# Six-layer network with recurrent, attention and convolution mixers and feed-forward blocks

A Trainium2 kernel in Tile, and a series of changes to it. Each change is traced through the code, then its result is given.

The kernel keeps a 256 by 1024 activation in SBUF as `self.x` and runs each layer's mixer and feed-forward blocks on it. Weights arrive as one stream: `Stream.take` loads units of 3072 columns by DMA, splits chunks of 1024 into a high and a low part on ScalarE and VectorE, and records each block's position and columns in `desc`. TensorE multiplies the split parts into PSUM tiles, and ScalarE and VectorE evacuate them. `weave` interleaves a `main` generator of projections with job generators such as `hg_pair`, `swa` or `fox`, and `unlocked`, `done` and `finished` govern the order in which their code is traced. Tile derives the semaphores from that traced order and gives each tile a slot of its tag at its first write.

## The inputs

The reference program's inputs, by name, type and shape:

~~~text
x: float32 [1, 256, 1024]
ffn1_norm: float32 [4, 1024]
ffn1_w_gu: float32 [4, 1024, 5632]
ffn1_w_down: float32 [4, 2816, 1024]
mix_norm: float32 [4, 1024]
ffn2_norm: float32 [4, 1024]
ffn2_w_gu: float32 [4, 1024, 5632]
ffn2_w_down: float32 [4, 2816, 1024]
hg_lb_logits: float32 [4, 1024]
hg_w_in: float32 [2, 1024, 5120]
hg_g_norm: float32 [2, 128]
hg_w_out: float32 [2, 1024, 1024]
na_w_in: float32 [1, 1024, 3072]
na_q_norm: float32 [1, 64]
na_k_norm: float32 [1, 64]
na_rpb: float32 [1, 16, 15, 31]
na_w_out: float32 [1, 1024, 1024]
mla_w_in: float32 [1, 1024, 1056]
mla_q_a_norm: float32 [1, 768]
mla_w_uq: float32 [1, 768, 1536]
mla_kv_a_norm: float32 [1, 256]
mla_w_ukv: float32 [1, 256, 2048]
mla_q_norm: float32 [1, 96]
mla_k_norm: float32 [1, 96]
mla_w_out: float32 [1, 1024, 1024]
rel_bias_2: float32 [32, 4]
ffn1_norm_2: float32 [2, 1024]
ffn1_w_gate_2: float32 [2, 1024, 2816]
ffn1_w_up_2: float32 [2, 1024, 2816]
ffn1_w_down_2: float32 [2, 2816, 1024]
mix_norm_2: float32 [2, 1024]
w_in_2: float32 [2, 1024, 6660]
b_forget_2: float32 [2, 4]
conf_dw_2: float32 [2, 31, 256]
conf_dw_b_2: float32 [2, 256]
conf_ln_g_2: float32 [2, 256]
conf_ln_b_2: float32 [2, 256]
conf_w_out_2: float32 [2, 256, 1024]
sc_conv_2: float32 [2, 3, 256]
sc_w_out_2: float32 [2, 256, 1024]
swa_q_norm_2: float32 [2, 64]
swa_k_norm_2: float32 [2, 64]
swa_sink_2: float32 [2, 4]
swa_w_o_2: float32 [2, 256, 1024]
fox_q_norm_2: float32 [2, 64]
fox_k_norm_2: float32 [2, 64]
fox_w_o_2: float32 [2, 256, 1024]
w_out_2: float32 [2, 1024, 1024]
ffn2_norm_2: float32 [2, 1024]
ffn2_w_gate_2: float32 [2, 1024, 2816]
ffn2_w_up_2: float32 [2, 1024, 2816]
ffn2_w_down_2: float32 [2, 2816, 1024]
~~~

## The kernel

This version passes the check below. Parts that the changes do not touch are left out, as marked.

~~~python
from contextlib import ExitStack
import numpy as np
import concourse.bass as bass
import concourse.tile as tile
from concourse import mybir
F32 = mybir.dt.float32
F32R = mybir.dt.float32r
U32 = mybir.dt.uint32
AF = mybir.ActivationFunctionType
ALU = mybir.AluOpType
AX = mybir.AxisListType
PSUM = bass.MemoryType.PSUM
P = 128
T = 256
D = 1024
FF = 2816
UNIT = 3072
CH = 1024
NEG = -1e30
HG_LAG, HG_RATE, HG_PRI = 3, 3, 300
NA_LAG, NA_RATE = 3, 1
MLA_LAG, MLA_RATE = 3, 1
CONV_Y = 1
BR_LAG, BR_RATE = 2, 3
BR_ORDER = ((1, 0), (1, 1), (2, 0), (2, 1), (3, 0), (0, 0), (3, 1), (0, 1))
def _fm(v):
    v = np.asarray(v)
    return v.reshape(-1, P).T
def _rep(v):
    v = np.asarray(v).reshape(1, -1)
    return np.broadcast_to(v, (P, v.shape[1]))
def _params():
# ... lines 33 to 37 left out
    for l in range(2):
# ... lines 39 to 47 left out
        for nm in ("swa_q", "swa_k", "fox_q", "fox_k"):
            p.append(((nm, l), 1, lambda i, l=l, nm=nm: _fm(np.tile(i[nm + "_norm_2"][l], 2))))
# ... lines 50 to 52 left out
    p.append(("na_q", 1, lambda i: _fm(np.tile(i["na_q_norm"][0], 2))))
    p.append(("na_k", 1, lambda i: _fm(np.tile(i["na_k_norm"][0], 2))))
# ... lines 55 to 64 left out
_PCOL = {}
# ... lines 66 to 69 left out
NPAR = _n
_CCOL = {}
# ... lines 72 to 75 left out
NCST = _cn
# ... lines 77 to 125 left out
def _ap(t, off, dims):
    a = t if isinstance(t, bass.AP) else t[:]
    return bass.AP(a.tensor, a.offset + off, [list(a.ap[0])] + [list(d) for d in dims])
class Stream:
    def __init__(self, tc, w, raw, hl):
# ... lines 131 to 133 left out
    def _unit(self, u):
        if u not in self.rawt:
            t = self.raw.tile([P, UNIT], F32, name="raw")
            step = CH if u < 2 else UNIT
            for o in range(0, UNIT, step):
                self.nc.sync.dma_start(out=t[:, o:o + step], in_=self.w[u, :, o:o + step])
            self.rawt[u] = t
        return self.rawt[u]
    def _split(self, c):
        u, o = divmod(c * CH, UNIT)
        if c in self.H or u >= self.w.shape[0]:
            return
        r = self._unit(u)
        H = self.hl.tile([P, CH], F32R, name="wH")
        L = self.hl.tile([P, CH], F32R, name="wL")
        self.nc.scalar.activation(H, r[:, o:o + CH], AF.Copy)
        self.nc.vector.tensor_tensor(L, r[:, o:o + CH], H[:].bitcast(F32), ALU.subtract)
        self.H[c], self.L[c] = H, L
    def take(self, cols, k):
        n = sum(x[3] for x in cols)
        c, o = divmod(self.pos, CH)
        if o + n > CH:
            c, o = c + 1, 0
            self.pos = c * CH
        for a in range(3):
            self._split(c + a)
        self.desc.append((self.pos, cols, k))
        self.pos += n
        return self.H[c][:, o:o + n], self.L[c][:, o:o + n]
class Pairs:
    def __init__(self, tiles):
        self.tiles = tiles
# ... lines 166 to 168 left out
class Net:
    def __init__(self, tc, es, w, x, par, cst, lev, nab, swb):
        self.tc, self.nc = tc, tc.nc
        nc = self.nc
        pool = lambda n, b, **k: es.enter_context(tc.tile_pool(name=n, bufs=b, **k))
# ... lines 174 to 176 left out
        self.x = self.cp.tile([P, 2, D], F32, name="x")
        xs = x.rearrange("(t p) d -> p t d", p=P)
        self.XH = self.cp.tile([P, 8, T], F32R, name="XH")
        self.XL = self.cp.tile([P, 8, T], F32R, name="XL")
        self.par = self.cp.tile([P, NPAR], F32, name="par")
        self.cst = self.cp.tile([P, NCST], F32, name="cstt")
# ... lines 183 to 190 left out
        self.mh = self.cp.tile([P, 32], F32, name="mh")
# ... lines 192 to 200 left out
    def rsqrt(self, s, n, scale, eps=1e-6):
        nc, sm = self.nc, self.sm
        v = sm.tile([P, 32], F32, name="rv")[:, :n]
        y = sm.tile([P, 32], F32, name="ry")[:, :n]
        w = sm.tile([P, 32], F32, name="rw")[:, :n]
# ... lines 206 to 210 left out
        o = sm.tile([P, 32], F32, name="ro")[:, :n]
        nc.vector.tensor_tensor(o, y, w, ALU.mult)
        return o
    def split(self, H, L, ps, scale=None):
        nc = self.nc
        if scale is None:
            nc.scalar.activation(H, ps, AF.Copy)
            nc.vector.tensor_tensor(L, ps, H.bitcast(F32), ALU.subtract)
        else:
            nc.scalar.activation(H, ps, AF.Copy, scale=scale)
            nc.vector.scalar_tensor_tensor(L, ps, scale, H.bitcast(F32), ALU.mult, ALU.subtract)
    def tr(self, out, in_):
        self.nc.tensor.transpose(out, in_, self.idn)
    def split_x(self, c, gain, tpp):
        tp = tpp.tile([P, 512], F32, name="tp")
# ... lines 226 to 228 left out
    def stats(self, sp, jb=1):
        nc = self.nc
        ss = self.sm.tile([P, 2], F32, name="ss")
        for t in range(2):
            j = sp.tile([P, D], F32, name="junk", bufs=jb)
            nc.scalar.activation(j, self.x[:, t], AF.Square, accum_out=ss[:, t:t + 1])
        return self.rsqrt(ss, 2, 1.0 / D)
    def proj_g(self, XH, XL, nk, cols, mm, evac):
        n = sum(c[3] for c in cols)
        ps = [mm.tile([P, 512], F32, name="mm")[:, :n] for _ in range(2)]
        for k in range(nk):
            H, L = self.st.take(cols, k)
            self.mm3(ps, XH, XL, k, H, L, k == 0, k == nk - 1)
            if k < nk - 1:
                yield
        evac(ps)
        yield
    def weave(self, main, jobs, lag, rate, pri=0):
        self.unlocked = self.finished = 0
        active, nxt, alive = [], 0, True
        while alive or active or nxt < len(jobs):
            if nxt < min(len(jobs), self.unlocked) and (not active or active[-1][1] >= lag):
                active.append([jobs[nxt], 0])
                nxt += 1
            for a in list(active):
                a[1] += 1
                with self.tc.high_priority(offset=pri):
                    over = next(a[0], StopIteration) is StopIteration
                if over:
                    active.remove(a)
                    self.finished += 1
            for _ in range(rate if active else 1):
                if alive and next(main, StopIteration) is StopIteration:
                    alive = False
    def mm3(self, ps, XH, XL, k, H, L, start, stop):
# ... lines 264 to 269 left out
    def residual(self, ps, n, scale, gain, tpp):
        nc = self.nc
        for t in range(2):
            xs = self.x[:, t, n * 512:(n + 1) * 512]
            if scale is None:
                nc.vector.tensor_tensor(xs, ps[t], xs, ALU.add)
            else:
                nc.vector.scalar_tensor_tensor(xs, ps[t], scale, xs, ALU.mult, ALU.add)
            if gain is None:
                nc.sync.dma_start(out=self.out[t * P:(t + 1) * P, n * 512:(n + 1) * 512], in_=xs)
        if gain is not None:
            for c in range(4):
                self.split_x(n * 4 + c, gain, tpp)
    def out_proj_g(self, H, L, nk, name, l, scale, gain, mm, tpp, need=lambda k: 0):
        for n in range(2):
            ps = [mm.tile([P, 512], F32, name="mm") for _ in range(2)]
            for k in range(nk):
                while self.finished < need(k):
                    yield
                wH, wL = self.st.take([(name, l, n * 512, 512)], k)
                self.mm3(ps, H, L, k, wH, wL, k == 0, k == nk - 1)
                yield
            self.residual(ps, n, scale, gain, tpp)
    def out_proj2_g(self, H, L, nk, name, l, gain, mm, tpp, early, need):
        ps = [[mm.tile([P, 512], F32, name="mm") for _ in range(2)] for _ in range(2)]
# ... lines 295 to 312 left out
    def ffn(self, gcols, dname, dl, gain):
        nc, tc = self.nc, self.tc
        with ExitStack() as es:
            pool = lambda n, b, **k: es.enter_context(tc.tile_pool(name=n, bufs=b, reuse_waits="tile", **k))
# ... lines 317 to 319 left out
            hH = hp.tile([P, 22, T], F32R, name="hH")
            hL = hp.tile([P, 22, T], F32R, name="hL")
            for b in range(6):
                n = 512 if b < 5 else 256
                ps = [[mm.tile([P, 512], F32, name="mm")[:, :n] for _ in range(2)] for _ in range(2)]
                for k in range(8):
                    for gu in range(2):
                        nm, l, c0 = gcols[gu]
                        H, L = self.st.take([(nm, l, c0 + b * 512, n)], k)
                        self.mm3(ps[gu], self.XH, self.XL, k, H, L, k == 0, k == 7)
                hs = []
                for t in range(2):
                    sg = tmp.tile([P, 512], F32, name="sg")[:, :n]
                    h = tmp.tile([P, 512], F32, name="h")[:, :n]
# ... lines 334 to 339 left out
    def split_pairs(self, hs, nch, H, L, k0, tpp, scale=None):
        for c in range(0, nch, 2):
            tp = tpp.tile([P, 512], F32, name="tp")
            for i in range(2):
                for t in range(2):
                    self.tr(tp[:, (2 * i + t) * P:(2 * i + t + 1) * P], hs[t][:, (c + i) * P:(c + i + 1) * P])
            k = k0 + c
            self.split(H[:, k:k + 2].rearrange("p a b -> p (a b)"),
                       L[:, k:k + 2].rearrange("p a b -> p (a b)"), tp, scale)
    def pv(self, P_, blocks, V, vh, ot, slot, tpp, ptb, eng):
        nc = self.nc
        n = len(blocks)
        pt = tpp.tile([P, 512], F32, name="tp")
        for i in range(n):
            self.tr(pt[:, i * P:(i + 1) * P], P_[:, i * P:(i + 1) * P])
        ps = ptb.tile([P, 512], F32, name="pts")
        if eng == "act":
            nc.scalar.activation(ps[:, :n * P], pt[:, :n * P], AF.Copy)
        else:
            nc.vector.tensor_copy(ps[:, :n * P], pt[:, :n * P])
# ... lines 360 to 366 left out
    def lower_bounds(self):
        nc, cp = self.nc, self.cp
        lg = self.pc("lb", 0, 32).rearrange("p (l h) -> p l h", l=4)
        m = self.sm.tile([P, 8], F32, name="lbm")
# ... lines 371 to 373 left out
        e = self.sm.tile([P, 4, 8], F32, name="lbe")
        nc.vector.tensor_tensor(e, lg, m.unsqueeze(1).to_broadcast([P, 4, 8]), ALU.subtract)
        nc.scalar.activation(e, e, AF.Exp)
        s = self.sm.tile([P, 8], F32, name="lbs")
# ... lines 378 to 385 left out
        for l in (0, 3):
            A = cp.tile([P, 8], F32, name=f"lbA{l}")
            B = cp.tile([P, 8], F32, name=f"lbB{l}")
            N = cp.tile([P, 8], F32, name=f"lbN{l}")
            nc.vector.tensor_tensor(A, e[:, l], e[:, 0], ALU.subtract)
            nc.vector.tensor_scalar(B, A, -0.5, 0.5, ALU.mult, ALU.add)
            nc.vector.tensor_scalar(N, A, 0.5, -0.5, ALU.mult, ALU.add)
            nc.vector.tensor_tensor(A, A, B, ALU.add)
            self.lbs.append((A, B, N))
    def hgrn2(self, la, gain):
        nc, tc = self.nc, self.tc
        with ExitStack() as es:
            pool = lambda n, b, **k: es.enter_context(tc.tile_pool(name=n, bufs=b, reuse_waits="tile", **k))
# ... lines 399 to 401 left out
            lev = hp.tile([P, 7, P], U32, name="lev")
            nc.gpsimd.dma_start(out=lev, in_=self.lev_in)
            rh = self.sm.tile([P, 2], F32, name="rh")
            nc.vector.tensor_scalar(rh, r, 0.5, None, ALU.mult)
            oH = hp.tile([P, 8, T], F32R, name="oH")
            oL = hp.tile([P, 8, T], F32R, name="oL")
            W = "hg_w_in"
            got = {}
            def evac(name, func, sc):
                def f(ps):
                    g = gp.tile([P, 2, 512], F32, name=name, tag=name[:3])
                    for t in range(2):
                        nc.scalar.activation(g[:, t], ps[t], func, scale=sc[:, t:t + 1])
                    got[name] = g
                return f
            def main():
                for p in range(4):
                    c = p * T
                    yield from self.proj_g(self.XH, self.XL, 8, [(W, la, 1024 + c, T), (W, la, 2048 + c, T)], mm,
                                           evac("zfb", AF.Tanh, rh))
                    yield from self.proj_g(self.XH, self.XL, 8, [(W, la, c, T), (W, la, 3072 + c, T)], mm,
                                           evac("zqv", AF.Copy, r))
                    jobs[p] = self.hg_pair(la, p, got, got["zfb"], got["zqv"], lev, oH, oL, tpp, lv, hd)
                    self.unlocked = p + 1
                    if p % 2 == 1:
                        yield from self.proj_g(self.XH, self.XL, 8, [(W, la, 4096 + c - T, 512)], mm,
                                               evac("zg%d" % (p // 2), AF.Silu, r))
                yield from self.out_proj2_g(oH, oL, 8, "hg_w_out", la, gain, mm, tpp, 6, lambda k: k // 2 + 1)
            jobs = [None] * 4
            self.weave(main(), jobs, HG_LAG, HG_RATE, HG_PRI)
    def hg_pair(self, la, p, got, zfb, zqv, lev, oH, oL, tpp, lv, hd):
        nc = self.nc
        A_, B_, N_ = self.lbs[la]
        W = 2 * T
        F = hd.tile([P, 2, W], F32, name="F", bufs=1)
        K2 = hd.tile([P, 2, W], F32, name="K2")
        Q2 = hd.tile([P, 2, W], F32, name="Q2")
        for d in range(2):
            tz = tpp.tile([P, 512], F32, name="tp")
# ... lines 441 to 449 left out
        tq = tpp.tile([P, 512], F32, name="tp")
# ... lines 451 to 453 left out
        qT = hd.tile([P, W], F32, name="w2", bufs=4)
        nc.scalar.activation(qT, tq, AF.Copy, scale=float(P) ** -0.5)
        nc.vector.tensor_tensor(Q2, qT.unsqueeze(1).to_broadcast([P, 2, W]), F, ALU.mult)
        kd = hd.tile([P, W], F32, name="w2", bufs=4)
# ... lines 458 to 460 left out
        A = hd.tile([P, 2, 2, T], F32, name="A")
        diag = _ap(A, 0, [[2 * T, 2], [T + P, 2], [1, P]])
        ps = lv.tile([P, 512], F32, name="lv")
        for i in range(4):
            s = slice(i * P, (i + 1) * P)
            nc.tensor.matmul(ps[:, s], kd[:, s], qT[:, s], start=True, stop=True)
        nc.scalar.activation(diag, ps.rearrange("p (h i t) -> p h i t", h=2, i=2), AF.Copy)
        for j in range(7):
            m = 1 << j
            kc = hd.tile([P, W], F32, name="kc")
            nc.scalar.activation(kc.rearrange("p (n h m) -> p n h m", h=2, m=m),
                                 _ap(K2, 0, [[2 * m, W // (2 * m)], [W + m, 2], [1, m]]), AF.Copy)
            if j < 6:
                Tn = hd.tile([P, 2, nb // 2], F32, name=f"T{j}")
                nc.gpsimd.tensor_tensor(Tn, _ap(Tt, 0, [[nb, 2], [2, nb // 2]]), _ap(Tt, 1, [[nb, 2], [2, nb // 2]]),
                                        ALU.mult)
            ps = lv.tile([P, 512], F32, name="lv")
# ... lines 478 to 490 left out
        ps = lv.tile([P, 512], F32, name="lv")
        for h in range(2):
            o = h * T
            nc.tensor.matmul(ps[:, o:o + P], K2[:, 0, o:o + P], Q2[:, 0, o + P:o + T], start=True, stop=True)
            nc.tensor.matmul(ps[:, o + P:o + T], K2[:, 1, o + P:o + T], Q2[:, 1, o:o + P], start=True, stop=True)
        nc.scalar.activation(_ap(A, P, [[2 * T, 2], [1, T]]), ps.rearrange("p (h t) -> p h t", h=2), AF.Copy)
        yield
        po = lv.tile([P, 512], F32, name="lv")
# ... lines 499 to 503 left out
        sq = hd.tile([P, W], F32, name="w2", bufs=4)
        ss = self.sm.tile([P, 4], F32, name="ss4")
# ... lines 506 to 512 left out
        og = hd.tile([P, W], F32, name="w2", bufs=4)
# ... lines 514 to 519 left out
        to = tpp.tile([P, 512], F32, name="tp")
# ... lines 521 to 525 left out
    def na(self, gain):
        nc, tc = self.nc, self.tc
        with ExitStack() as es:
            pool = lambda n, b, **k: es.enter_context(tc.tile_pool(name=n, bufs=b, reuse_waits="tile", **k))
# ... lines 530 to 533 left out
            oH = hp.tile([P, 8, T], F32R, name="oH")
            oL = hp.tile([P, 8, T], F32R, name="oL")
            W = "na_w_in"
            jobs = [None] * 8
            def main():
                for G in range(4):
                    qk = gp.tile([P, 2, 2, T], F32, name="qk")
                    ss = self.sm.tile([P, 2, 2, 4], F32, name="ss16")
                    def evac_qk(ps):
                        for t in range(2):
                            sq = hd.tile([P, 512], F32, name="sq")
                            nc.scalar.activation(qk[:, t], ps[t].rearrange("p (a b) -> p a b", a=2), AF.Copy,
                                                 scale=r[:, t:t + 1])
                            nc.scalar.activation(sq, ps[t], AF.Square, scale=r[:, t:t + 1])
                            nc.vector.tensor_reduce(ss[:, t], sq.rearrange("p (a h d) -> p a h d", a=2, d=64), AX.X,
                                                    ALU.add)
                        rs = self.rsqrt(ss.rearrange("p a b c -> p (a b c)"), 16, 1.0 / 64)
                        for t in range(2):
                            v = qk[:, t].rearrange("p a (h d) -> p (a h) d", d=64)
                            nc.vector.tensor_tensor(v, v, rs[:, t * 8:t * 8 + 8].unsqueeze(2).to_broadcast([P, 8, 64]),
                                                    ALU.mult)
                    yield from self.proj_g(self.XH, self.XL, 8, [(W, 0, G * T, T), (W, 0, D + G * T, T)], mm, evac_qk)
                    if G % 2 == 0:
                        V = gp.tile([P, 2, 8, 66], F32, name="V")
                        nc.gpsimd.memset(V[:, :, :, 64:65], 1.0)
                        def evac_v(ps):
                            for t in range(2):
                                nc.scalar.activation(V[:, t, :, 0:64], ps[t].rearrange("p (h d) -> p h d", d=64),
                                                     AF.Copy, scale=r[:, t:t + 1])
                        yield from self.proj_g(self.XH, self.XL, 8, [(W, 0, 2 * D + G * T, 512)], mm, evac_v)
                    for c in range(2):
                        k = G * 2 + c
                        jobs[k] = self.na_pair(k, qk, c, V, oH, oL, tpp, sp_, op, hd)
                    self.unlocked = G * 2 + 2
                yield from self.out_proj_g(oH, oL, 8, "na_w_out", 0, None, gain, mm, tpp, lambda k: k + 1)
            self.weave(main(), jobs, NA_LAG, NA_RATE)
    def na_pair(self, k, qk, c, V, oH, oL, tpp, sp_, op, hd):
        nc = self.nc
        biases = []
        for hh in range(2):
            bias = hd.tile([P, 384], F32, name="bias", bufs=4)
            nc.sync.dma_start(out=bias, in_=self.nab[k * 2 + hh])
            biases.append(bias)
        tp = tpp.tile([P, 512], F32, name="tp")
# ... lines 578 to 580 left out
        qkT = hd.tile([P, 2, T], F32, name="qkT")
# ... lines 582 to 585 left out
        for hh in range(2):
            S = sp_.tile([P, 512], F32, name="S")
# ... lines 588 to 590 left out
            s = hd.tile([P, 2, T], F32, name="s")
            nc.vector.scalar_tensor_tensor(s, S.rearrange("p (a b) -> p a b", a=2), 0.125,
                                           _ap(biases[hh], P, [[-P, 2], [1, T]]), ALU.mult, ALU.add)
            nm_ = self.sm.tile([P, 2], F32, name="nm")
            nc.vector.tensor_reduce(nm_, s, AX.X, ALU.max, negate=True)
            pr = hd.tile([P, 2, T], F32, name="pr")
# ... lines 597 to 600 left out
        ot = op.tile([P, 512], F32, name="ot")[:, :264].rearrange("p (a b) -> p a b", a=4)
# ... lines 602 to 606 left out
    def o_out(self, ot, oH, oL, k, tpp, hd, den=None):
        nc = self.nc
        rc = self.sm.tile([P, 4], F32, name="rc")
# ... lines 610 to 614 left out
        o = hd.tile([P, 2, P], F32, name="o")
# ... lines 616 to 619 left out
        tp = tpp.tile([P, 512], F32, name="tp")
# ... lines 621 to 624 left out
    def mla(self, gain):
        nc, tc = self.nc, self.tc
        with ExitStack() as es:
            pool = lambda n, b, **k: es.enter_context(tc.tile_pool(name=n, bufs=b, reuse_waits="tile", **k))
# ... lines 629 to 632 left out
            oH = hp.tile([P, 8, T], F32R, name="oH")
            oL = hp.tile([P, 8, T], F32R, name="oL")
            cH = hp.tile([P, 8, T], F32R, name="cH")
            cL = hp.tile([P, 8, T], F32R, name="cL")
            C = hp.tile([P, 2, 1056], F32, name="C")
            ss = self.sm.tile([P, 2, 4], F32, name="ss4")
            rc = self.cc("rc").rearrange("p (t d) -> p t d", t=2)
            rs = self.cc("rs").rearrange("p (t d) -> p t d", t=2)
            tab = hp.tile([P, 2, 2, 2, 32], F32, name="tab")
# ... lines 642 to 645 left out
            kr = hp.tile([P, 2, 32], F32, name="kr")
            kr2 = hp.tile([P, 2, 32], F32, name="kr2")
# ... lines 648 to 653 left out
            def square_sum(i, a, b):
                for t in range(2):
                    j = gp.tile([P, D], F32, name="junk", bufs=1)
                    nc.scalar.activation(j[:, :b - a], C[:, t, a:b], AF.Square, accum_out=ss[:, t, i:i + 1])
            def chunks(a, b):
                for c in range(a, b):
                    tp = tpp.tile([P, 512], F32, name="tp")
# ... lines 661 to 663 left out
            def main():
                W = "mla_w_in"
# ... lines 666 to 678 left out
                for b in range(4):
                    V = gp.tile([P, 2, 4, 66], F32, name="V")
                    K = gp.tile([P, 2, 4, 96], F32, name="K")
                    nc.gpsimd.memset(V[:, :, :, 64:65], 1.0)
                    sk = self.sm.tile([P, 2, 4], F32, name="sk")
                    def evac_kv(ps):
                        for t in range(2):
                            v = ps[t].rearrange("p (h d) -> p h d", d=P)
                            nc.scalar.activation(K[:, t, :, 0:64], v[:, :, 0:64], AF.Copy, scale=rk[:, t:t + 1])
                            nc.scalar.activation(V[:, t, :, 0:64], v[:, :, 64:128], AF.Copy, scale=rk[:, t:t + 1])
                            j = hd.tile([P, 4, 64], F32, name="sqk")
                            nc.scalar.activation(j, v[:, :, 0:64], AF.Square, scale=rk[:, t:t + 1])
# ... lines 691 to 704 left out
                    Q = gp.tile([P, 2, 4, 96], F32, name="Q")
                    def evac_q(ps):
                        sq = self.sm.tile([P, 2, 4], F32, name="sqh")
                        for t in range(2):
                            v = ps[t].rearrange("p (h d) -> p h d", d=96)
                            nc.scalar.activation(Q[:, t], v, AF.Copy, scale=rq[:, t:t + 1])
                            j = hd.tile([P, 4, 96], F32, name="sqq")
                            nc.scalar.activation(j, v, AF.Square, scale=rq[:, t:t + 1])
                            nc.vector.tensor_reduce(sq[:, t], j, AX.X, ALU.add)
                        qr = self.rsqrt(sq.rearrange("p t h -> p (t h)"), 8, 1.0 / 96)
                        for t in range(2):
# ... lines 716 to 718 left out
                            x1 = hd.tile([P, 4, 32], F32, name="x1")
                            x2 = hd.tile([P, 4, 32], F32, name="x2")
# ... lines 721 to 728 left out
                    for c in range(2):
                        jobs[b * 2 + c] = self.mla_pair(b * 2 + c, Q, K, V, oH, oL, tpp, sp_, op, hd)
                    self.unlocked = b * 2 + 2
                yield from self.out_proj_g(oH, oL, 8, "mla_w_out", 0, None, gain, mm, tpp, lambda k: k + 1)
            self.weave(main(), jobs, MLA_LAG, MLA_RATE)
    def mla_pair(self, k, Q, K, V, oH, oL, tpp, sp_, op, hd):
        nc = self.nc
        sc = 96.0 ** -0.5
        prs = []
        for hh in range(2):
            h = k % 2 * 2 + hh
            tp = tpp.tile([P, 512], F32, name="tp")
# ... lines 741 to 743 left out
            qkT = hd.tile([P, 2, T], F32, name="qkT")
            for i, nm in enumerate(("mla_q", "mla_k")):
                nc.scalar.activation(qkT[:96, i], tp[:96, i * T:(i + 1) * T], AF.Copy, scale=self.pc(nm)[:96])
            yield
            S = sp_.tile([P, 512], F32, name="S")
# ... lines 749 to 751 left out
            nm_ = self.sm.tile([P, 2], F32, name="nm")
            nc.vector.tensor_reduce(nm_, S.rearrange("p (a b) -> p a b", a=2), AX.X, ALU.max)
            nc.vector.tensor_scalar(nm_, nm_, -sc, None, ALU.mult)
            pr = hd.tile([P, 2, T], F32, name="pr")
# ... lines 756 to 759 left out
        ot = op.tile([P, 512], F32, name="ot")[:, :264].rearrange("p (a b) -> p a b", a=4)
# ... lines 761 to 765 left out
    def branches(self, l, gain):
        nc, tc = self.nc, self.tc
        W = "w_in_2"
        with ExitStack() as es:
            pool = lambda n, b, **k: es.enter_context(tc.tile_pool(name=n, bufs=b, reuse_waits="tile", **k))
# ... lines 771 to 774 left out
            rh = self.sm.tile([P, 2], F32, name="rh")
            nc.vector.tensor_scalar(rh, r, 0.5, None, ALU.mult)
            swb = hp.tile([P, 4, 384], F32, name="swb")
            nc.gpsimd.dma_start(out=swb, in_=self.swb_in)
            bH = {b: hp.tile([P, 2, T], F32R, name="bH", bufs=4) for b in (1, 2, 3, 0)}
            bL = {b: hp.tile([P, 2, T], F32R, name="bL", bufs=4) for b in (1, 2, 3, 0)}
            fqk = hp.tile([P, 2, 512], F32, name="fqk")
            fV = hp.tile([P, 2, 4, 66], F32, name="fV")
            aqk = hp.tile([P, 2, 384], F32, name="aqk")
            aV = hp.tile([P, 2, 2, 66], F32, name="aV")
            up = hp.tile([P, 2, 30 + T], F32, name="up")
            vp = hp.tile([P, 2, 2 + T], F32, name="vp")
            lf = hp.tile([P, 2, 4], F32, name="lf")
            cq = hp.tile([P, 2, 4], F32, name="cq")
            mg = hp.tile([P, 2, D], F32, name="mg")
            u, sb, u2 = (hp.tile([P, 2, T], F32, name="u", bufs=4) for _ in range(3))
# ... lines 791 to 794 left out
            done = set()
            def zproj(cols, evac):
                return self.proj_g(self.XH, self.XL, 8, [(W, l, c, w) for c, w in cols], mm, evac)
            def to_feature(src, dst):
                tp = tpp.tile([P, 512], F32, name="tp")
                for c in range(2):
                    for t in range(2):
                        self.tr(tp[:, (2 * c + t) * P:(2 * c + t + 1) * P], src[:, t, c * P:(c + 1) * P])
                if dst is not None:
                    nc.scalar.activation(dst, tp.rearrange("p (c t) -> p c t", c=2), AF.Copy)
                return tp
            def evac_conv(ps):
                for t in range(2):
                    th = hd.tile([P, T], F32, name="th")
                    ca = hd.tile([P, T], F32, name="ca")
                    nc.scalar.activation(th, ps[t][:, T:512], AF.Tanh, scale=rh[:, t:t + 1])
                    nc.scalar.activation(ca, ps[t][:, 0:T], AF.Copy, scale=rh[:, t:t + 1])
                    nc.vector.scalar_tensor_tensor(u[:, t], th, 1.0, ca, ALU.add, ALU.mult)
            def evac_fqk(ps):
                for t in range(2):
                    nc.scalar.activation(fqk[:, t], ps[t], AF.Copy, scale=r[:, t:t + 1])
            def evac_fv(ps):
                for t in range(2):
                    nc.scalar.activation(fV[:, t, :, 0:64], ps[t].rearrange("p (h d) -> p h d", d=64), AF.Copy,
                                         scale=r[:, t:t + 1])
            def evac_sb(ps):
                z = self.sm.tile([P, 2, 4], F32, name="z")
                za = self.sm.tile([P, 2, 4], F32, name="za")
                for t in range(2):
                    nc.scalar.activation(sb[:, t], ps[t][:, 0:T], AF.Copy, scale=r[:, t:t + 1])
                    nc.vector.scalar_tensor_tensor(z[:, t], ps[t][:, T:T + 4], r[:, t:t + 1], self.pc(("bf", l), 0, 4),
                                                   ALU.mult, ALU.add)
                nc.vector.scalar_tensor_tensor(za, z, -1.0, z, ALU.mult, ALU.min)
                nc.scalar.activation(za, za, AF.Exp)
                nc.scalar.activation(za, za, AF.Ln, bias=1.0)
                nc.vector.scalar_tensor_tensor(lf, z, 0.0, za, ALU.min, ALU.subtract)
            def evac_sc(ps):
                for t in range(2):
                    ca = hd.tile([P, T], F32, name="ca")
                    nc.scalar.activation(ca, ps[t][:, 0:T], AF.Copy, scale=r[:, t:t + 1])
                    nc.vector.scalar_tensor_tensor(u2[:, t], ps[t][:, T:512], r[:, t:t + 1], ca, ALU.mult, ALU.mult)
            def evac_swa(ps):
                for t in range(2):
                    nc.scalar.activation(aqk[:, t], ps[t][:, 0:384], AF.Copy, scale=r[:, t:t + 1])
                    nc.scalar.activation(aV[:, t, :, 0:64], ps[t][:, 384:512].rearrange("p (h d) -> p h d", d=64),
                                         AF.Copy, scale=r[:, t:t + 1])
            def conv():
                to_feature(u, up[:, :, 30:])
                yield
                acc = hp.tile([P, 2, T], F32, name="u", bufs=4)
                for j in range(31):
                    for c in range(2):
                        w = self.pc(("dw", l), c * 31 + j)
                        src = up[:, c, j:j + T]
                        if j == 0:
                            nc.vector.tensor_scalar(acc[:, c], src, w, self.pc(("dwb", l), c), ALU.mult, ALU.add)
                        else:
                            nc.vector.scalar_tensor_tensor(acc[:, c], src, w, acc[:, c], ALU.mult, ALU.add)
                    for _ in range(CONV_Y):
                        yield
                tp = tpp.tile([P, 512], F32, name="tp")
                for t in range(2):
                    for c in range(2):
                        self.tr(tp[:, (2 * t + c) * P:(2 * t + c + 1) * P], acc[:, c, t * P:(t + 1) * P])
                mu = self.sm.tile([P, 2], F32, name="mu")
                nc.vector.tensor_reduce(mu, tp.rearrange("p (t c) -> p t c", t=2), AX.X, ALU.add)
                nc.vector.tensor_scalar(mu, mu, 1.0 / 256, None, ALU.mult)
                y = hp.tile([P, 2, T], F32, name="u", bufs=4)
                vs = self.sm.tile([P, 2], F32, name="vs")
                for t in range(2):
                    nc.vector.tensor_scalar(y[:, t], tp[:, t * T:(t + 1) * T], mu[:, t:t + 1], None, ALU.subtract)
                    j = hd.tile([P, T], F32, name="th")
                    nc.scalar.activation(j, y[:, t], AF.Square, accum_out=vs[:, t:t + 1])
                yield
                rv = self.rsqrt(vs, 2, 1.0 / 256)
                for t in range(2):
                    nc.vector.tensor_scalar(y[:, t], y[:, t], rv[:, t:t + 1], None, ALU.mult)
                gh = self.sm.tile([P, 4], F32, name="gh")
                nc.vector.tensor_scalar(gh[:, 0:2], self.pc(("lng", l), 0, 2), 0.5, None, ALU.mult)
                nc.vector.tensor_scalar(gh[:, 2:4], self.pc(("lnb", l), 0, 2), 0.5, None, ALU.mult)
                yield
                tp = to_feature(y, None)
                for c in range(2):
                    th = hd.tile([P, T], F32, name="th")
                    v = hd.tile([P, T], F32, name="ca")
                    nc.scalar.activation(v, tp[:, c * T:(c + 1) * T], AF.Identity, scale=gh[:, c:c + 1],
                                         bias=gh[:, 2 + c:3 + c])
                    nc.scalar.activation(th, v, AF.Tanh)
                    nc.vector.scalar_tensor_tensor(v, th, 1.0, v, ALU.add, ALU.mult)
                    self.split(bH[0][:, c], bL[0][:, c], v)
                    yield
                done.add(0)
            def short_conv():
                to_feature(u2, vp[:, :, 2:])
                yield
                tp = to_feature(sb, None)
                for c in range(2):
                    v = hd.tile([P, T], F32, name="cv", bufs=1)
                    for j in range(3):
                        w = self.pc(("sc", l), c * 3 + j)
                        if j == 0:
                            nc.vector.tensor_scalar(v, vp[:, c, 0:T], w, None, ALU.mult)
                        else:
                            nc.vector.scalar_tensor_tensor(v, vp[:, c, j:j + T], w, v, ALU.mult, ALU.add)
                    nc.vector.tensor_tensor(v, tp[:, c * T:(c + 1) * T], v, ALU.mult)
                    self.split(bH[1][:, c], bL[1][:, c], v)
                    yield
                done.add(1)
            blocks = [(0, 0), (1, 0), (1, 1)]
            def qk_norm(src, nh):
                ss = self.sm.tile([P, 2, 8], F32, name="ss16")
                for t in range(2):
                    j = hd.tile([P, 512], F32, name="sq", bufs=1)
# ... lines 908 to 914 left out
            def chunkT(src, c, gkey):
                tp = tpp.tile([P, 512], F32, name="tp")
                for t in range(2):
                    self.tr(tp[:, t * P:(t + 1) * P], src[:, t, c * P:(c + 1) * P])
                o = hd.tile([P, T], F32, name="cT", bufs=3)
                nc.scalar.activation(o, tp[:, :T], AF.Copy, scale=self.pc(gkey))
                return o
            def scores(q, k, rows):
                S = sp_.tile([P, 512], F32, name="S")
# ... lines 924 to 926 left out
            def expd(s, nm_):
                pr = hd.tile([P, 384], F32, name="pr")
# ... lines 929 to 931 left out
            def swa():
                qk_norm(aqk, 6)
                yield
                kT = chunkT(aqk, 2, ("swa_k", l))
                qTs = [chunkT(aqk, g, ("swa_q", l)) for g in range(2)]
                yield
                for hk in range(2):
                    ot = op.tile([P, 512], F32, name="ot")[:, :264].rearrange("p (a b) -> p a b", a=4)
                    den = self.sm.tile([P, 4], F32, name="den")
                    for g in range(2):
                        head = hk * 2 + g
                        S = scores(qTs[g], kT, slice(hk * 64, hk * 64 + 64))
                        s = hd.tile([P, 384], F32, name="s")
                        nc.vector.scalar_tensor_tensor(s, S[:, :384], 0.125, swb[:, head], ALU.mult, ALU.add)
                        nm_ = self.sm.tile([P, 2], F32, name="nm")
                        nc.vector.tensor_reduce(nm_[:, 0:1], s[:, 0:P], AX.X, ALU.max)
                        nc.vector.tensor_reduce(nm_[:, 1:2], s[:, P:384], AX.X, ALU.max)
                        sk = self.pc(("sink", l), head)
                        nc.vector.tensor_scalar(nm_, nm_, sk, -1.0, ALU.max, ALU.mult)
                        nc.scalar.activation(den[:, g * 2:g * 2 + 2], nm_, AF.Exp, bias=sk)
                        pr = expd(s, nm_)
                        yield
                        yield from self.pv(pr, blocks, aV, hk, ot, (g * 2, g * 2 + 1), tpp, hd, "act")
                    yield from self.o_out(ot, bH[2], bL[2], hk, tpp, hd, den=den)
                done.add(2)
            def fox():
                qk_norm(fqk, 8)
                pc_ = sp_.tile([P, 512], F32, name="S")
                tri = self.cc("tri")
                nc.tensor.matmul(pc_[:, 0:4], tri[:, 0:P], lf[:, 0], start=True, stop=True)
                nc.tensor.matmul(pc_[:, 4:8], tri[:, P:T], lf[:, 0], start=True, stop=False)
                nc.tensor.matmul(pc_[:, 4:8], tri[:, 0:P], lf[:, 1], start=False, stop=True)
                nc.vector.tensor_copy(cq, pc_[:, 0:8].rearrange("p (t h) -> p t h", t=2))
                yield
                for c in range(2):
                    qT = chunkT(fqk, c, ("fox_q", l))
                    kT = chunkT(fqk, 2 + c, ("fox_k", l))
                    yield
                    ot = op.tile([P, 512], F32, name="ot")[:, :264].rearrange("p (a b) -> p a b", a=4)
                    for g in range(2):
                        head = c * 2 + g
                        lb = hd.tile([P, 2, P], F32, name="lfb", bufs=1)
                        nc.vector.tensor_copy(lb, lf[:, :, head:head + 1].to_broadcast([P, 2, P]))
                        ck = sp_.tile([P, 512], F32, name="S")
                        nc.tensor.matmul(ck[:, 0:T], lb[:, 0], tri, start=True, stop=False)
                        nc.tensor.matmul(ck[:, P:T], lb[:, 1], tri[:, 0:P], start=False, stop=True)
                        dd = hd.tile([P, 384], F32, name="dd", bufs=1)
                        nc.vector.tensor_scalar(dd[:, 0:P], ck[:, 0:P], -1.0, cq[:, 0, head:head + 1], ALU.mult, ALU.add)
                        nc.vector.tensor_scalar(dd[:, P:384], ck[:, 0:T], -1.0, cq[:, 1, head:head + 1], ALU.mult,
                                                ALU.add)
                        dg = _ap(dd, 0, [[T, 2], [1, P]])
                        nc.vector.tensor_tensor(dg, dg, self.cc("cmask").unsqueeze(1).to_broadcast([P, 2, P]), ALU.add)
                        yield
                        S = scores(qT, kT, slice(g * 64, g * 64 + 64))
                        s = hd.tile([P, 384], F32, name="s")
                        nc.vector.scalar_tensor_tensor(s, S[:, :384], 0.125, dd, ALU.mult, ALU.add)
                        nm_ = self.sm.tile([P, 2], F32, name="nm")
                        nc.vector.tensor_reduce(nm_[:, 0:1], s[:, 0:P], AX.X, ALU.max, negate=True)
                        nc.vector.tensor_reduce(nm_[:, 1:2], s[:, P:384], AX.X, ALU.max, negate=True)
                        pr = expd(s, nm_)
                        yield
                        yield from self.pv(pr, blocks, fV, head, ot, (g * 2, g * 2 + 1), tpp, hd, "act")
                    yield from self.o_out(ot, bH[3], bL[3], c, tpp, hd)
                done.add(3)
            names = ("conf_w_out_2", "sc_w_out_2", "swa_w_o_2", "fox_w_o_2")
            def gated(b, n, first):
                gate = hp.tile([P, D], F32, name="junk", bufs=3).rearrange("p (t d) -> p t d", t=2)
# ... lines 999 to 1001 left out
                def evac_branch(ps):
                    for t in range(2):
# ... lines 1004 to 1006 left out
                        else:
                            pg = hd.tile([P, 512], F32, name="pg")
                            nc.vector.scalar_tensor_tensor(pg, gate[:, t], 1.0, ps[t], ALU.add, ALU.mult)
                            nc.vector.tensor_tensor(m, m, pg, ALU.add)
                yield from zproj([(2564 + b * D + n * 512, 512)], evac_gate)
                while b not in done:
                    yield
                yield from self.proj_g(bH[b], bL[b], 2, [(names[b], l, n * 512, 512)], mm, evac_branch)
            def main():
                mH, mL = [], []
                def branch(i):
                    b, n = BR_ORDER[i]
                    yield from gated(b, n, n not in [x[1] for x in BR_ORDER[:i]])
                    if n not in [x[1] for x in BR_ORDER[i + 1:]]:
                        for c in range(2 * n, 2 * n + 2):
                            mH.append(hp.tile([P, 2, T], F32R, name="bH", bufs=4))
                            mL.append(hp.tile([P, 2, T], F32R, name="bL", bufs=4))
                            self.split_pairs([mg[:, t, c * T:(c + 1) * T] for t in range(2)], 2, mH[c], mL[c], 0, tpp,
                                             0.5)
                        yield
                yield from zproj([(0, 512)], evac_conv)
                self.unlocked = 1
                yield from zproj([(512, 256), (2560, 4)], evac_sb)
                yield from zproj([(768, 512)], evac_sc)
                self.unlocked = 2
                yield from zproj([(1280, 64), (1408, 64), (1344, 64), (1472, 64), (1536, 256)], evac_swa)
                self.unlocked = 3
                yield from branch(0)
                yield from branch(1)
                yield from zproj([(1792, 512)], evac_fqk)
                yield from zproj([(2304, 256)], evac_fv)
                self.unlocked = 4
                for i in range(2, 8):
                    yield from branch(i)
                yield from self.out_proj_g(Pairs(mH), Pairs(mL), 8, "w_out_2", l, None, gain, mm, tpp)
            self.weave(main(), [conv(), short_conv(), swa(), fox()], BR_LAG, BR_RATE)
    def run(self, out, layers):
        nc, tc = self.nc, self.tc
        self.out = out
        with tc.tile_pool(name="tp", bufs=2, space=PSUM) as tpp:
            for c in range(8):
                self.split_x(c, ("n1", layers[0]), tpp)
        self.lower_bounds()
        for i, l in enumerate(layers):
            nxt = ("n1", layers[i + 1]) if i + 1 < len(layers) else None
            if l < 4:
# ... lines 1053 to 1061 left out
def _units(layers):
    pos = 0
    def block(nk, n, times=1):
        nonlocal pos
        for _ in range(nk * times):
            if pos % CH + n > CH:
                pos += CH - pos % CH
            pos += n
    for l in layers:
        for half in range(2):
            if half:
                if l in (0, 3):
                    block(8, 512, 12)
                elif l == 1:
                    block(8, 512, 8)
                elif l == 2:
                    block(8, 288)
                    block(8, 512)
                    block(8, 256)
                    for _ in range(4):
                        block(2, 512)
                        block(6, 384)
                    block(8, 512, 2)
                else:
                    for n in (512, 260, 512, 512):
                        block(8, n)
                    for i in range(8):
                        if i == 2:
                            block(8, 512)
                            block(8, 256)
                        block(8, 512)
                        block(2, 512)
                    block(8, 512, 2)
            for b in range(6):
                block(16, 512 if b < 5 else 256)
            block(22, 512, 2)
    return -(-pos // UNIT)
def _build(tc, out, w, x, par, cst, lev, nab, swb, layers=range(6)):
    with ExitStack() as es:
        net = Net(tc, es, w, x, par, cst, lev, nab, swb)
        net.run(out, list(layers))
        return net.st
# ... lines 1104 to 1113 left out
def kernel(**inputs):
# ... lines 1115 to 1120 left out
    w = nc.dram_tensor("w", (nu, P, UNIT), F32, kind="ExternalInput").ap()
    args = {k: nc.dram_tensor(k, a.shape, mybir.dt.from_np(a.dtype), kind="ExternalInput").ap() for k, a in arrays.items()}
    out = nc.dram_tensor("out_0_dram", (T, D), F32, kind="ExternalOutput").ap()
    with tile.TileContext(nc) as tc:
        st = _build(tc, out, w, **args)
    assert -(-st.pos // UNIT) == nu
# ... lines 1127 to 1130 left out
~~~

## The check

Each version is built for the chip and then run in the instruction-level simulator with its race detector on. The run must end, and the outputs must be finite and agree with the reference within bounds. A version can fail by a data race (a PSUM bank conflict among them), a semaphore race, a deadlock, NaN or inf, wrong values, a read of memory that it has not written, or a refusal by the build. The simulator fills memory that was never written with NaN and refuses most reads of bytes that still belong to an earlier tile. Tile gives a tile its slot at its first write; tiles of one tag take their slots in the order in which the code first writes them, while other ready work may be reordered; a deadlock over slots is found when the kernel is built.

## Change 1, to the kernel above

~~~diff
--- before.py
+++ after.py
@@ -776,8 +776,8 @@
             nc.vector.tensor_scalar(rh, r, 0.5, None, ALU.mult)
             swb = hp.tile([P, 4, 384], F32, name="swb")
             nc.gpsimd.dma_start(out=swb, in_=self.swb_in)
-            bH = {b: hp.tile([P, 2, T], F32R, name="bH", bufs=4) for b in (1, 2, 3, 0)}
-            bL = {b: hp.tile([P, 2, T], F32R, name="bL", bufs=4) for b in (1, 2, 3, 0)}
+            bH = [hp.tile([P, 2, T], F32R, name="bH", bufs=4) for _ in range(4)]
+            bL = [hp.tile([P, 2, T], F32R, name="bL", bufs=4) for _ in range(4)]
             fqk = hp.tile([P, 2, 512], F32, name="fqk")
             fV = hp.tile([P, 2, 4, 66], F32, name="fV")
             aqk = hp.tile([P, 2, 384], F32, name="aqk")
~~~

The change makes `bH` and `bL` lists of four tiles, created in index order 0 to 3, where they were dicts created in the order 1, 2, 3, 0. Two things are to be checked: whether the "bH" and "bL" slots that `mH` and `mL` take come free without waiting on work queued behind them, and whether `bH[b]` and `bL[b]` name the same tile in each branch's writer and in `gated`.

Both tags have `bufs=4`, and a tile takes its slot at its first write, so the order of the tile() calls assigns nothing. `mH[0]` and `mH[1]` are made after position 5 of `BR_ORDER`, the last entry with n = 0. Before that, `while b not in done` has held the projections of all four branches, (3, 0) and (0, 0) last, so all four branch tiles are already written in code. The last reads of `bH[1]` and `bH[2]` are the projections of (1, 1) at position 1 and (2, 1) at position 3. Two slots come free for two tiles. `mH[2]` and `mH[3]` follow position 7, after the last reads of `bH[3]` at position 6 and `bH[0]` at position 7. Every release rests on matmuls earlier in `main`, and "bL" counts the same.

`range(4)` puts the tile for branch b at list index b. `conv` splits into `bH[0]`, `short_conv` into `bH[1]`, `swa` passes `bH[2]` to `o_out` and `fox` passes `bH[3]`. `gated` reads `bH[b]` and `bL[b]` beside `names[b]`, in that same numbering.

Verdict: it passes the check.

Result: the version passed the check.

## Change 2, to the kernel above

~~~diff
--- before.py
+++ after.py
@@ -252,9 +252,7 @@
                 nxt += 1
             for a in list(active):
                 a[1] += 1
-                with self.tc.high_priority(offset=pri):
-                    over = next(a[0], StopIteration) is StopIteration
-                if over:
+                if next(a[0], StopIteration) is StopIteration:
                     active.remove(a)
                     self.finished += 1
             for _ in range(rate if active else 1):
~~~

The change has `weave` advance each job without the `high_priority` context, so that `pri`, and with it `HG_PRI`, no longer has any effect. Two things are to be checked: whether tile dependences alone, without the priority offset, order all that `hg_pair` shares with `main`, and whether the "tp" and "lv" slots can be handed out at the jobs' ordinary priority without a circular wait.

`weave` still calls `next` on every active job and then on `main` `rate` times, or once with no job active, and the tests on `lag` and `unlocked` stand, so the code is traced in the same sequence. `main` writes "zfb" and "zqv" through `evac` before it sets `jobs[p]` and `self.unlocked = p + 1`, and the body of `hg_pair` runs only at a later `next`. `lev` is loaded before the weave, and `oH` and `oL` go from the jobs to `out_proj2_g`. Tile draws these edges from the traced accesses; a priority adds or removes none.

The "lv" tiles whose use is printed in full are filled by matmuls and copied out by ScalarE before the code asks for the next one, as with `diag`. First writes within "tp" and within "lv" follow code order under any priority, and a slot returns when its tile's accessors are done. The offset only chose among ready instructions, so it never decided which tile of a tag came next. Work that is ready stays ready until picked. Each tag hands the same number of slots to the same sequence of tiles, and no instruction gains a condition, so, as the kernel above gets to its end under one priority, it does under the other.

Verdict: it passes the check.

Result: the version passed the check.

## Change 3, to the kernel above

~~~diff
--- before.py
+++ after.py
@@ -1083,12 +1083,9 @@
                         block(6, 384)
                     block(8, 512, 2)
                 else:
-                    for n in (512, 260, 512, 512):
+                    for n in (512, 512, 260, 512, 512, 256):
                         block(8, n)
-                    for i in range(8):
-                        if i == 2:
-                            block(8, 512)
-                            block(8, 256)
+                    for _ in range(8):
                         block(8, 512)
                         block(2, 512)
                     block(8, 512, 2)
~~~

The change reorders the blocks that `_units` counts for the last kind of layer, putting all six projections before the eight gated branches, while `main` in `branches` keeps its order. Two things are to be checked: whether padding around the 260-wide block leaves `_units` equal to the count from `st.pos`, and whether the contents of `w` are laid out by the order in which `take` reads them.

`block` and `take` pad by one rule: a block that would cross a 1024 boundary starts the next chunk. The mixer enters on a boundary, since the 512-wide and 256-wide blocks before it fill whole chunks and the 288-wide and 384-wide runs are each followed by a 512-wide block that does not fit. In `main`'s order the chunks run 4 for the first projection, then eight blocks of 260 at three per chunk, ending 520 into the third. As 520 + 512 exceeds 1024, the next block starts at 7. Then come 15, 25 after two branches, 31, 61, and 69 after the output. The new order gives 8, then 10 plus 520, padded to 11, then 19, 21, 61 and 69. Both the end and its alignment agree, so the assert on `st.pos` holds.

`take` stores `(self.pos, cols, k)` in `desc` from its own position, and `_build` returns that stream. `_units` handles only widths and counts and returns one integer. It names no column, so it cannot move any weight; the reading order stays that of `main`.

Verdict: it passes the check.

Result: the version passed the check.
